# A change to a kernel

A Trainium2 kernel in raw Bass. Each change is traced through the code before it is run; then its result is given, and at the end why.

## The inputs

From the reference program:

~~~python
D_MODEL = 1024
BATCH = 1
SEQ = 512
DEPTH = 1
HEAD_DIM = 64
RWKV_HEADS = 16
RWKV_DIM = RWKV_HEADS * HEAD_DIM
DECAY_LORA = 64
AAA_LORA = 64
GATE_LORA = 160
GN_EPS = HEAD_DIM * 1e-5
RWKV_IN = 3 * RWKV_DIM + DECAY_LORA + AAA_LORA + GATE_LORA
DIL_GROUPS = ((128, 1), (512, 4), (2048, 16))
HEADS_PER_GROUP = 4
ATTN_HEADS = 3 * HEADS_PER_GROUP
ATTN_DIM = ATTN_HEADS * HEAD_DIM
ATTN_OUT_DIM = HEADS_PER_GROUP * HEAD_DIM
IN_SPLITS = (RWKV_DIM, RWKV_DIM, RWKV_DIM, DECAY_LORA, AAA_LORA, GATE_LORA,
             ATTN_DIM, ATTN_DIM, ATTN_DIM, D_MODEL, D_MODEL)
N_IN = RWKV_IN + 3 * ATTN_DIM + 2 * D_MODEL
MEM_LEN = 256
XATTN_HEADS = 4
XATTN_HEAD_DIM = D_MODEL // XATTN_HEADS
FFN_DIM = 4 * D_MODEL
NORM_EPS = 1e-6
DEPTH_2 = 2
F_WIDTH = D_MODEL
F_GROUP_DIM = 128
F_GROUPS = F_WIDTH // F_GROUP_DIM
RET_HEADS = 4
RET_DK = D_MODEL // RET_HEADS
RET_DV = D_MODEL // RET_HEADS
RET_QK = RET_HEADS * RET_DK
RET_V = RET_HEADS * RET_DV
CHUNK = 128
N_MOD = 6
def setup_inputs(seed=0):
    out = dict(first_inputs(seed))
    for name, value in second_inputs(seed + 1).items():
        if name != "x":
            out[name + "_2"] = value
    return out
def setup_inputs(seed=0):
    import zlib
    import numpy as np
    out = dict(_drawn_inputs(seed))
    spreads = {}
    factors = {'norm_mix_g': 3.945,
     'w2': 3.452,
     'a0': 4.133,
     'k_k': 5.35,
     'k_a': 3.173,
     'gn_w': 8.0,
     'gn_b': 8.0,
     'norm_x_g': 8.0,
     'norm_mem_g': 8.0,
     'norm_ffn_g': 3.089,
     'norm1_g_2': 7.319,
     'norm2_g_2': 6.045,
     'conv_b_2': 6.457,
     'final_g_2': 2.843}
    for name, (base, spread) in spreads.items():
        noise = np.random.default_rng([zlib.crc32(name.encode()), seed]).standard_normal(out[name].shape)
        drawn = base * np.exp(spread * noise) if base else spread * noise
        out[name] = __import__('jax').numpy.asarray(drawn.astype(out[name].dtype))
    for name, factor in factors.items():
        out[name] = (out[name] * factor).astype(out[name].dtype)
    return out
~~~

## The kernel

This version passes the check below. Parts that the changes do not touch are left out, as marked.

~~~python
import itertools
from contextlib import ExitStack
import numpy as np
import concourse.bass as bass
from concourse import mybir
P = 128
F32 = mybir.dt.float32
F32R = mybir.dt.float32r
ALU = mybir.AluOpType
ACT = mybir.ActivationFunctionType
AX_X = mybir.AxisListType.X
D = 1024
S = 512
M = 256
KT = D // P
TC = S // P
# ... lines 17 to 24 left out
RING, RAWS = 5, 3
# ... lines 26 to 43 left out
PARAMS = [("g_mix", 8), ("mu", 27), ("w0", 8), ("a0", 8), ("k_k", 8), ("k_a", 8), ("r_k", 8), ("gn_w", 8),
          ("gn_b", 8), ("g_x", 8), ("g_mem", 8), ("g_ffn", 8), ("g_final", 8), ("c", ADA_CHUNKS), ("g_out", 8)]
# ... lines 46 to 49 left out
TABLE = [("ident", 128), ("ones", 128), ("heads", 128), ("centre", 128), ("strict", 64), ("incl", 64), ("level", 6 * 64),
# ... lines 51 to 56 left out
class Plan:
    def __init__(self):
        self.tiles, self.stages, self.source, self.conv, self.splits, self.gates = [], {}, [], [], {}, {}
    def unit(self, *source):
        self.source.append(source)
        return len(self.source) - 1
    def plain(self, name, weight, layer, col, n, row=0, k=KT, src="A1"):
        start, per = len(self.tiles), UNIT // P
        for j in range(n):
            blocks = []
            for i in range(k):
                b = j * k + i
                if b % per == 0:
                    self.unit("blocks", weight, layer, row, col, k, b, min(per, n * k - b))
                blocks.append((len(self.source) - 1, P * (b % per), i))
            self.tiles.append(dict(blocks=blocks, src=src, rows=False))
        self.stages[name] = (start, len(self.tiles))
    def pairs(self, name, one, other, n):
        start = len(self.tiles)
        for j in range(n):
            for weight, layer, col, src in (one, other):
                u = self.unit("blocks", weight, layer, 0, col + P * j, KT, 0, KT)
                self.tiles.append(dict(blocks=[(u, P * i, i) for i in range(KT)], src=src, rows=False))
        self.stages[name] = (start, len(self.tiles))
    def gated(self, name, gate, other, n):
# ... lines 82 to 85 left out
        for which, j in order:
            weight, layer, col, src = (gate, other)[which]
            u = self.unit("blocks", weight, layer, 0, col + P * j, KT, 0, KT)
# ... lines 89 to 92 left out
    def token_major(self, name, weight, layer, col, cols, token_tiles, src="A1"):
        start = len(self.tiles)
        for c0 in range(0, cols, 512):
            w = min(512, cols - c0)
            per = UNIT // w
            us = [self.unit("rows", weight, layer, per * P * q, col + c0, w, per) for q in range(KT // per)]
# ... lines 99 to 104 left out
            self.tiles[t]["bank"] = BANKS - 1
# ... lines 106 to 123 left out
def make_plan():
# ... lines 125 to 138 left out
        p.tiles[t]["bank"] = j % (BANKS - 1)
# ... lines 140 to 152 left out
        p.tiles[t]["bank"] = j
    p.tiles[p.stages["x_q"][0]]["bank"] = 2
    p.split_halves("n_ffn", "A1", "x_q")
    before = "x_out"
# ... lines 157 to 160 left out
        before = f"down{c}"
    for l in range(LAYERS):
# ... lines 163 to 172 left out
        p.gated(f"ret_out{l}", ("w_in_2", l, 6144, "A1"), ("w_ret_2", l, 0, "A2"), 8)
        p.split(f"m{l}", "A1", 8, f"ret_out{l}", 2)
        p.plain(f"out{l}", "w_out_2", l, 0, 8)
        p.split_halves(f"n2_{l}", "A1", f"out{l}")
        before = f"ret_out{l}"
        for c, (a, n) in enumerate(chunks_of(FF2)):
            p.pairs(f"ff_in{l}_{c}", ("ffn_up_2", l, P * a, "A1"), ("ffn_up_2", l, P * (FF2 + a), "A1"), n)
# ... lines 180 to 187 stand in the diff
    tiles, stages, conv, splits = plan.tiles, plan.stages, plan.conv, plan.splits
    n_units = len(plan.source)
    last_block = {}
    for t, T in enumerate(tiles):
        for i, (u, _, _) in enumerate(T["blocks"]):
            last_block[u] = (t, i)
    UNIT_FREE, within = {}, 0
# ... lines 195 to 202 left out
    with ctx:
# ... lines 204 to 206 left out
        def sem(name):
            if name not in sems:
                sems[name] = ctx.enter_context(nc.semaphore(name))
            return sems[name]
        w_raw = sb("w_raw", [P, RAWS, UNIT])
        w_hi = sb("w_hi", [P, RING, UNIT], F32R)
        w_lo = sb("w_lo", [P, RING, UNIT], F32R)
# ... lines 214 to 221 left out
        tmp = sb("tmp", [P, 2, S])
# ... lines 223 to 232 left out
        psum = ctx.enter_context(nc.psum_tensor("bank", [P, 8, 512], F32))
        banks = [psum[:, i, :] for i in range(8)]
# ... lines 235 to 247 left out
        def prm(name, j=0, n=1):
            return params[:, PCOL[name][0] + j:PCOL[name][0] + j + n]
        def tab(name):
            return table[:, TCOL[name][0]:TCOL[name][1]]
        ident, ones, heads, centring, strict, incl, ident_c, reset, quads = (
            tab(n) for n in ("ident", "ones", "heads", "centre", "strict", "incl", "ident_c", "reset", "quads"))
        level = tab("level").rearrange("p (l s) -> p l s", s=CH)
        H = take(KT, S)
# ... lines 256 to 291 left out
        YO = tmp
# ... lines 293 to 328 left out
        HAS_SINE = DFT[:, 896:897]
# ... lines 330 to 377 left out
            return tiles[t]["bank"]
        def evacuated(eng, t):
            eng.wait_ge(sem(f"bank_free{bank_of(t)}"), tiles[t]["use"])
# ... lines 381 to 399 left out
        def units_until(end):
# ... lines 401 to 404 left out
            return max([min(at)] + [u + RING for u in at if at[u] <= end])
# ... lines 406 to 459 left out
        def rsqrt(n):
            return stats[:, n % 2, :]
# ... lines 462 to 479 left out
        def half_cols(h):
            return slice(W2 * h, W2 * (h + 1))
# ... lines 482 to 485 left out
        def spare_slots(name):
            t0, t1 = stages[CLOSED[name]][0] + FULL, stages[CLOSED[name]][1] - 1
            return RING - 1 - tiles[t1]["blocks"][-1][0] + tiles[t0]["blocks"][0][0]
        REQUESTS = [(None, TC)]
        REQUESTS += [(stages["rkv0"][1] - 1, 2 * TC, 3)]
        for p in range(PAIRS):
            last = stages[f"rkv{p + 1}"][1] - 1 if p + 1 < PAIRS else stages["gate_a"][0] + 3
            REQUESTS += [(last, 2 * TC)] * (p > 0) + [(last, 2 * TC, 3)] * (p + 1 < PAIRS)
        REQUESTS += [(stages["gate_a"][1] - 1, 2 * TC)]
        REQUESTS += [(stages["mix_out"][0] + 4, M // P), (stages["mem_k"][0] + 4, TC)] + half_requests("ffn")
        REQUESTS += half_requests("final")
        for l in range(LAYERS):
            if l:
                REQUESTS += half_requests(f"n1_{l}")
            for hd in range(XH):
                before = f"ret_k{l}_{hd + 1}" if hd + 1 < XH else f"ret_g{l}_{hd}"
# ... lines 502 to 507 stand in the diff
            first_up = min(u for u, _, _ in tiles[stages["up0"][0]]["blocks"])
            for u in range(n_units):
                n = u - first_up - 3 - ADA_LATE
                for i in (ada_units(n) if 0 <= n < ADA_SPAN else ()):
                    if i == 0:
                        sp.wait_ge(sem("x_done"), 1)
                    if i >= 4:
                        sp.wait_ge(sem("ada_used"), i - 3)
                    sp.dma_start(ADA_W[:, i % 4, :], ap["ada"][i]).then_inc(sem(f"ada_landed{i % 4}"), 16)
                if u == 2:
                    sp.wait_ge(sem(f"ld_x{len(X_PARTS) - 1}"), 16)
                if u == 3:
                    sp.dma_start(table[:, 256:TTOTAL], ap["table"][:, 256:TTOTAL]).then_inc(sem("ld_masks"), 16)
                    sp.dma_start(DIST, ap["dist"]).then_inc(sem("ld_dist"), 16)
                k = u % RAWS
                if u >= RAWS:
                    low_made(sp, u - RAWS)
                if u == 0:
                    sp.dma_start(params[:, 0:KT], ap["params"][:, 0:KT]).then_inc(sem("ld_gain"), 16)
                sp.dma_start(w_raw[:, k, :], ap["weights"][u]).then_inc(sem(f"w_landed{k}"), 16)
                for i in ((2,), (3, 4))[u] if u < 2 else ():
                    a, b = X_PARTS[i]
                    sp.dma_start(H[:, a:b, :], ap["x"][:, a:b, :]).then_inc(sem(f"ld_x{i}"), 16)
# ... lines 531 to 541 stand in the diff
            def low_weights(end):
                for u in range(done[0], min(end, n_units)):
                    if u in BY_VECTOR:
                        continue
                    k = u % RING
                    pool.wait_ge(sem("w_high" if u else "first_high"), u + 1)
                    if u >= RING:
                        unit_free(pool, u - RING)
                    for c in range(0, UNIT, UNIT // 4):
# ... lines 551 to 553 left out
                        ins = nc.gpsimd.tensor_tensor(w_lo[:, k, cols], w_raw[:, u % RAWS, cols], w_hi[:, k, cols].bitcast(F32),
# ... lines 555 to 558 left out
                done[0] = max(done[0], min(end, n_units))
# ... lines 560 to 563 left out
            for r, (t, cols, *ahead) in enumerate(REQUESTS):
                ahead = ahead[0] if ahead else AHEAD
                low_weights(max(u for u, _, _ in tiles[t]["blocks"]) + 1 + ahead if t is not None else AHEAD)
                pool.wait_ge(sem("stats_ready"), r + 1)
                if r >= 2:
                    pool.wait_ge(sem("spread"), r - 1)
# ... lines 570 to 575 stand in the diff
            def tile(t, first_conv, n=S, only=None, half=None, norm=None, scaled=True):
                T = tiles[t]
                if T["previous"] is not None and not only and half != 1:
                    evacuated(pe, T["previous"])
                if norm and half == 1 and not only:
                    pe.wait_ge(sem("half_taken"), half_tile(norm, t - stages[CLOSED[norm]][0]) + 1)
                cols = slice(0, n) if half is None else half_cols(half)
                late = KT if conv[first_conv][3] == half_cols(0) and half != 0 else 0
                src = acts[T["src"]] if scaled else acts["A2"]
                dst = banks[bank_of(t)]
                for i, (u, col, k) in enumerate(T["blocks"]):
                    if only is not None and i != only:
                        continue
# ... lines 589 to 599 left out
                    s = u % RING
# ... lines 601 to 665 left out
            def spread_half(norm, h):
                if norm == "final":
                    pe.wait_ge(sem("both_inverses"), h + 1)
                spread(banks[7 if h else 4], W2, first=TC // 2 if norm == "final" else 0)
# ... lines 670 to 695 left out
            def spread_residual():
                r = requests[0] - 2
                for c in range(TC):
                    mm = nc.tensor.transpose(banks[6][:, c * P:(c + 1) * P],
                                             rsqrt(r + c // 2)[:, c % 2:c % 2 + 1].to_broadcast([P, P]), ident)
                mm.then_inc(sem("residual_spread"), 1)
            def spread(bank, n=S, first=0):
# ... lines 703 to 705 left out
                for c in range(n // P):
                    mm = nc.tensor.transpose(bank[:, c * P:(c + 1) * P],
                                             rsqrt(r)[:, first + c:first + c + 1].to_broadcast([P, P]), ident)
                mm.then_inc(sem("spread"), 1)
# ... lines 710 to 715 left out
            def stage(name, split, n=S, norm=None, opened=0):
# ... lines 717 to 719 left out
                if norm:
                    sum_last(norm)
                    spread(banks[4])
# ... lines 723 to 725 left out
            def gated_stage(name, one, other, done=0):
                for t in range(stages[name][0] + done, stages[name][1]):
                    tile(t, splits[one if t in plan.gates[name][0] else other][0])
            pe.wait_ge(sem("warm_ready"), 1)
            for _ in range(3):
                nc.tensor.matmul(banks[7][:], tmp[:, 0, 0:P], tmp[:, 0, :], start=True, stop=True)
# ... lines 732 to 745 left out
            spread(banks[4])
# ... lines 747 to 772 left out
            def turn(it):
                pe.wait_ge(sem("att_p"), it + 1)
                pe.wait_ge(sem("att_scored"), min(it + 2, 2 * TC))
                for b, at, w in turned_banks(it):
                    for n in range(at, at + w, P):
                        e, k = divmod(n, att_width(it))
                        mm = nc.tensor.transpose(banks[b][:, n - at:n - at + P], SCS[it % 2][:, e, k:k + P], ident)
# ... lines 780 to 838 left out
            def turned(name, p, src):
                o = start_group(name, p)
                for d in range(NC // 2):
                    mm = nc.tensor.transpose(o[:, 0, P * d:P * (d + 1)], src[:, P * d:P * (d + 1)], ident)
# ... lines 843 to 892 left out
            def side(name, p):
# ... lines 894 to 910 left out
                elif name == "kb":
# ... lines 912 to 916 left out
                    mm.then_inc(sem("spread"), 1)
# ... lines 918 to 922 left out
                else:
                    requests[0] += 1
                    pe.wait_ge(sem("spread"), requests[0])
# ... lines 926 to 946 left out
            for p in range(PAIRS):
                due = KT * sum(len(beside(q)) for q in range(p + 1))
                def pieces(n):
# ... lines 950 to 1041 left out
                pieces(1)
# ... lines 1043 to 1049 left out
                pieces(2)
# ... lines 1051 to 1053 left out
                pieces(1)
                scan_step(b, 2)
                pieces(1)
                scan_step(b, 3)
                pieces(1)
                scan_step(b, 4)
                pieces(1)
                scan_step(b, 5)
                pieces(1)
# ... lines 1063 to 1082 left out
            for i, t in enumerate(range(*stages["mix_out"])):
# ... lines 1084 to 1087 left out
                if i == 4:
                    spread(banks[4], M)
            for i, t in enumerate(range(*stages["mem_k"])):
# ... lines 1091 to 1093 left out
                if i == 5:
                    spread(banks[4])
# ... lines 1096 to 1108 left out
            for hd in range(XH):
# ... lines 1110 to 1131 left out
                for m in range(2):
                    for c in range(TC):
                        mm = nc.tensor.transpose(banks[6 + m][:, c * P:(c + 1) * P], XP[:, c, m * P:(m + 1) * P], ident)
# ... lines 1135 to 1179 left out
            for l in range(LAYERS):
# ... lines 1181 to 1249 left out
                for hd in range(XH):
# ... lines 1251 to 1291 left out
                    spread(banks[6])
# ... lines 1293 to 1297 left out
                for c, _ in enumerate(chunks_of(FF2)):
                    for t in range(stages[f"ff_in{l}_{c}"][0] + (0 if c else 3), stages[f"ff_in{l}_{c}"][1]):
                        tile(t, splits[f"n2_{l}"][0])
                    opening(f"ff_out{l}_{c}", f"ff{l}_{c}", 2)
                    if c < len(chunks_of(FF2)) - 1:
                        for t in range(stages[f"ff_out{l}_{c}"][0] + 2, stages[f"ff_out{l}_{c}"][1]):
                            tile(t, splits[f"ff{l}_{c}"][0])
                    else:
                        closing(f"ff_out{l}_{c}", f"ff{l}_{c}", "out" if l == LAYERS - 1 else f"n1_{l + 1}", 2)
            both_sums("out", 1)
            spread_half("out", 1)
        @block.scalar
        def _(act):
            ahead = [0]
            counts = {}
            def done(ins, signal, wait=False):
                counts[signal] = counts.get(signal, 0) + 1
                ins.then_inc(sem(signal), 1)
                if wait:
                    act.wait_ge(sem(signal), counts[signal])
            def follow(t):
# ... lines 1319 to 1324 left out
            def cast_to(last):
                while ahead[0] <= last:
                    u, k = ahead[0], ahead[0] % RING
                    act.wait_ge(sem(f"w_landed{u % RAWS}"), 16 * (u // RAWS + 1))
                    if u >= RING:
                        unit_free(act, u - RING)
                    nc.scalar.copy(w_hi[:, k, :], w_raw[:, u % RAWS, :]).then_inc(sem("w_high"), 1)
                    ahead[0] += 1
            def take_tile(t, dst, n=S, func=ACT.Copy, scale=1.0, b0=0):
# ... lines 1334 to 1336 left out
                nc.scalar.activation(dst, banks[bank_of(t)][:, 0:n], func, scale=scale).then_inc(
                    sem(f"bank_free{bank_of(t)}"), 1)
            def take_high(t, dst, n=S, scale=1.0):
# ... lines 1340 to 1342 left out
                nc.scalar.activation(dst, banks[bank_of(t)][:, 0:n], ACT.Copy, scale=scale).then_inc(sem("xa_high"), 1)
            def high(q, shift=None, src=None):
# ... lines 1345 to 1350 left out
                o, x = acts[buf][:, 0, j, cols], tmp[:, q % 2, cols] if src is None else src
                ins = nc.scalar.copy(o, x) if shift is None else nc.scalar.activation(o, x, ACT.Identity, bias=shift)
# ... lines 1353 to 1369 left out
            def scaled_square(j, s, cols):
                if s >= 2:
                    act.wait_ge(sem("scaled_sq_used"), s - 1)
                nc.scalar.activation(scaled_squares[:, s % 2, cols], H[:, j, cols], ACT.Square,
                                     scale=prm("g_final", j)).then_inc(sem("scaled_sq_ready"), 1)
            def square_half(name, j, h):
# ... lines 1376 to 1381 left out
                nc.scalar.activation(squares[:, s % 2, half_cols(h)], H[:, j, half_cols(h)], ACT.Square).then_inc(
                    sem("sq_ready"), 1)
                if name == "final":
                    scaled_square(j, s - squares_before(name), half_cols(h))
            def closing(name, following=None):
                t0 = stages[CLOSED[name]][0]
                for j in range(FULL):
                    follow(t0 + j)
                    evacuated(act, t0 + j)
                    square(name, j, H[:, j, :])
# ... lines 1392 to 1412 left out
            for i, (a, b) in enumerate(X_PARTS[0:2]):
                act.dma_start(H[:, a:b, :], ap["x"][:, a:b, :]).then_inc(sem(f"ld_x{i}"), 16)
            act.wait_ge(sem("warm_ready"), 1)
            done(nc.scalar.activation(squares[:, 1, 0:8], tmp[:, 0, 0:8], ACT.Identity), "table_loaded", wait=True)
            act.wait_ge(sem("ld_gain"), 16)
            for j in range(KT):
# ... lines 1419 to 1421 left out
                done(nc.scalar.activation(acts["A2"][:, 0, j, :], H[:, j, :], ACT.Identity, scale=prm("g_mix", j)), "x_high")
                if j == 1:
                    act.wait_ge(sem("w_landed0"), 16)
                    nc.scalar.copy(w_hi[:, 0, UNIT // 2:UNIT], w_raw[:, 0, UNIT // 2:UNIT]).then_inc(sem("w_high"), 1)
# ... lines 1426 to 1428 left out
            for j in range(KT):
                square("mix", j, H[:, j, :])
# ... lines 1431 to 1438 left out
            def take_operand(t):
# ... lines 1440 to 1443 left out
                else:
                    take_tile(t, QK[:, 6 * half + j, :], scale=0.125 if j < 3 else 1.0)
# ... lines 1446 to 1466 left out
            def turned_out(it):
# ... lines 1468 to 1470 left out
                for b, at, w in turned_banks(it):
                    ins = nc.scalar.copy(PT[:, at:at + w], banks[b][:, 0:w])
                done(ins, "att_turned")
            def key_squares(p):
                act.wait_ge(sem("shift_done"), 3 + 3 * p + 2)
                done(nc.scalar.activation(RK, K, ACT.Square, scale=prm("k_k", p)), "rw_kk_sq")
            for it in range(2 * TC):
# ... lines 1478 to 1481 left out
                for e in range(2):
                    x, st = SCS[it % 2][:, e, 0:att_width(it)], att_stat[:, it % 2, :]
                    ins = nc.scalar.activation(x, x, ACT.Exp, bias=st[:, e:e + 1], scale=1.0, accum_out=st[:, 2 + e:3 + e])
                done(ins, "att_exp")
# ... lines 1486 to 1491 left out
            done(nc.scalar.activation(LORA[0:64, :], LORA[0:64, :], ACT.Tanh), "lora_ready")
            key_squares(0)
            turned_out(2 * TC - 1)
            for i in range(2):
                done(nc.scalar.activation(GD[:, i, :], GD[:, i, :], ACT.Sigmoid), "lora_ready")
            def raw(p, i):
                to_raw(stages[f"rkv{p}"][0] + i, 3 + 3 * p + i)
            def decay_sums(p):
                done(nc.scalar.activation(SW, SW, ACT.Copy, bias=0.5, scale=0.5), "rw_sw")
            def half_tanh(name, p, dst, bias):
                side_made(act, name, p)
                nc.scalar.activation(dst, banks[7][:], ACT.Tanh, bias=half_bias[:, bias + p:bias + p + 1],
                                     scale=0.5).then_inc(sem("side_emptied"), 1)
            def key_scales(p):
# ... lines 1506 to 1509 left out
                done(nc.scalar.copy(KEY_SCALES, rsqrt(r).unsqueeze(2).to_broadcast([P, 8, CH])), "key_scales")
            def decays(p, i):
                act.wait_ge(sem("rw_cs"), p + 1)
                dst, src, sign = ((W, CS, 1), (WI, CS, -1), (WX, WX, 1))[i]
                done(nc.scalar.activation(dst, src, ACT.Exp, scale=sign * LOG_DECAY), "rw_w")
            def high_products(p):
                act.wait_ge(sem("rw_rk"), p + 1)
                done(nc.scalar.copy(RKH, RK), "rk_high")
            def high_gate_weights(p):
                act.wait_ge(sem("lw_g_landed"), 16 * (p + 1))
                done(nc.scalar.copy(LW_G_HI, LW_G), "lw_g_high")
# ... lines 1521 to 1527 left out
            done(nc.scalar.copy(GD_HI, GD), "gate_inputs_high")
# ... lines 1529 to 1535 left out
            done(nc.scalar.copy(HEADS_R, heads), "heads_rounded", wait=True)
            high_products(0)
            for p in range(PAIRS):
# ... lines 1539 to 1557 left out
                def next_rates():
                    made(act, "zz", p)
                    z = slot_of("zz", p)
                    nc.scalar.activation(SW, z[:, 0, :], ACT.Tanh, bias=half_bias[:, p + 1:p + 2], scale=0.5)
                    nc.scalar.activation(A_, z[:, 1, :], ACT.Tanh, bias=half_bias[:, 9 + p:10 + p],
                                         scale=0.5).then_inc(sem("rw_emptied_a"), 1)
# ... lines 1564 to 1600 left out
                if p:
                    side_made(act, "zg", p - 1)
                    nc.scalar.copy(GATE, banks[7][:]).then_inc(sem("side_emptied"), 1)
# ... lines 1604 to 1618 left out
                done(nc.scalar.activation(by_token(YSQ.rearrange("p (d h s) -> p d h s", h=2, s=CH)), in_columns("Y", p, CH),
# ... lines 1620 to 1640 left out
            act.dma_start(H, ap["x"]).then_inc(sem("ld_x"), 16)
# ... lines 1642 to 1667 left out
            for j, t in enumerate(range(*stages["mem_k"])):
                for i in range(2 * j, min(2 * j + 2, KT)):
                    evacuated(act, stages["mix_out"][0] + i)
                    square("x", i, H[:, i, :])
# ... lines 1672 to 1689 left out
            def x_query(j):
                take_high(stages["x_q"][0] + j, XQ_HI[:, j % 4, :], scale=1.0 / 16)
# ... lines 1692 to 1694 left out
            for hd in range(XH):
                for c in range(TC):
                    act.wait_ge(sem("x_max"), TC * hd + c - c % 2 + 2)
                    done(nc.scalar.activation(XP[:, c, :], banks[4 + c // 2][:, M * (c % 2):M * (c % 2 + 1)], ACT.Exp,
                                              bias=x_stat[:, c, 0:1], scale=1.0, accum_out=x_stat[:, c, 1:2]), "x_scored")
# ... lines 1700 to 1706 left out
                for m in range(2):
                    done(nc.scalar.copy(XPT_HI[:, m, :], banks[6 + m][:]), "x_turned")
# ... lines 1709 to 1714 left out
            done(nc.scalar.activation(c_act, prm("c", 0, ADA_CHUNKS), ACT.Silu), "c_ready")
# ... lines 1716 to 1736 left out
            for l in range(LAYERS):
                act.dma_start(DFT, ap["dft"]).then_inc(sem("fourier_tables"), 16)
                high_halves(f"n1_{l}", f"n1_{l}" if l else "final", f"fourier_in{l}", shifts_of(l, 0))
                if l == 0:
                    act.wait_ge(sem("residual_spread"), 1)
                    nc.scalar.copy(square_sum[:], banks[6][:]).then_inc(sem("residual_copied"), 1)
                t0 = stages[f"fourier_in{l}"][0]
                for j in range(KT + 2):
# ... lines 1745 to 1748 left out
                    if 1 <= j <= KT:
# ... lines 1750 to 1752 left out
                        done(nc.scalar.copy(PF[:, :, p, CH * i:CH * (i + 1)],
# ... lines 1754 to 1756 left out
                    if j >= 3 and j % 2:
# ... lines 1758 to 1762 left out
                        done(nc.scalar.activation(SINES[:, 1:256], banks[6 + p % 2][:, HALF_WAVES:512], ACT.Copy,
                                                  scale=HAS_SINE), "f_sines")
# ... lines 1765 to 1767 left out
                nc.scalar.copy(NYQUIST[0:KT, HALF_WAVES:S], banks[4][0:KT, 255:0:-1])
                done(nc.scalar.copy(NYQUIST[0:KT, 0:HALF_WAVES], banks[4][0:KT, 0:HALF_WAVES]), "f_last_rows", wait=True)
# ... lines 1770 to 1778 left out
                def take_values(hd):
# ... lines 1780 to 1782 left out
                    for t in range(t0, t0 + TC):
# ... lines 1784 to 1787 left out
                        done(nc.scalar.activation(RV[:, c, :], src, ACT.Copy, scale=-1.0 / 256,
                                                  accum_out=ret_shift[:, c:c + 1]), "ret_meant", wait=True)
                        nc.scalar.activation(RV[:, c, :], src, ACT.Identity, bias=ret_shift[:, c:c + 1]).then_inc(
                            sem(f"bank_free{bank_of(t)}"), 1)
                    evacuated(act, t0 + TC - 1)
                    done(nc.scalar.copy(RV_HI, RV), "ret_high")
                def rotated_high(hd, i, dst, src):
                    act.wait_ge(sem("rotated"), 2 * (XH * l + hd) + i + 1)
                    done(nc.scalar.copy(dst, src), "ret_high")
                for hd in range(XH):
# ... lines 1798 to 1820 left out
                    for i in range(2):
                        act.wait_ge(sem("ret_masked"), TC * n + 2 * i + 2)
                        done(nc.scalar.copy(RP_HI[:, i], RP[:, 2 * i:2 * i + 2, :]), "ret_high")
                    follow(ahead_tiles[1])
                    for d in range(2):
                        act.wait_ge(sem("ret_y"), 2 * n + d + 1)
                        done(nc.scalar.activation(ROT[:, 2 + d, :], banks[6 + d][:], ACT.Square), "ret_sq")
                    for d in range(2):
                        done(nc.scalar.copy(RY[:, d, :], banks[6 + d][:]), "ret_copied")
# ... lines 1830 to 1844 left out
                for c, (a, n) in enumerate(chunks_of(FF2)):
                    t0 = stages[f"ff_in{l}_{c}"][0]
                    q = splits[f"ff{l}_{c}"][0]
                    for j in range(n):
# ... lines 1849 to 1854 left out
                        done(nc.scalar.activation(CONV[:, i % 2, 0, :], CONV[:, i % 2, 0, :], ACT.Gelu), "gelu")
# ... lines 1856 to 1860 left out
                        for t in range(t0, t0 + 8):
                            follow(t)
                    elif l < LAYERS - 1:
                        closing(f"n1_{l + 1}", f"fourier_in{l + 1}")
                    else:
                        closing("out")
# ... lines 1867 to 1872 stand in the diff
            V_ = nc.vector
            def do(ins, signal="vector_step", value=None):
                if value is None:
                    value = counts[signal] = counts.get(signal, 0) + 1
                ins.then_inc(sem(signal), 1)
                dve.wait_ge(sem(signal), value)
            def take_tile(t, make_op):
                tile_done(dve, t)
                do(make_op(banks[bank_of(t)]), f"bank_free{bank_of(t)}", tiles[t]["use"])
            def take_low(t, dst, high, n=S, scale=None):
                counts["xa_high"] = counts.get("xa_high", 0) + 1
                dve.wait_ge(sem("xa_high"), counts["xa_high"])
                if scale is None:
                    take_tile(t, lambda b: V_.tensor_tensor(dst, b[:, 0:n], high.bitcast(F32), ALU.subtract))
                else:
                    take_tile(t, lambda b: V_.scalar_tensor_tensor(dst, b[:, 0:n], scale, high.bitcast(F32), ALU.mult,
                                                                   ALU.subtract))
            def low(q, shift=None, src=None):
# ... lines 1891 to 1895 left out
                x = tmp[:, q % 2, cols] if src is None else src
# ... lines 1897 to 1900 left out
            def low_weights(u):
                k = u % RING
                dve.wait_ge(sem("w_high"), u + 1)
                unit_free(dve, u - RING)
                do(V_.tensor_tensor(w_lo[:, k, :], w_raw[:, u % RAWS, :], w_hi[:, k, :].bitcast(F32), ALU.subtract), "w_low_vector")
            def split_all(split, make_op, shifts=None, weights={}, beside=lambda j: None):
                q0, q1 = splits[split]
                for q in range(q0, q1):
                    make_op(q - q0, tmp[:, q % 2, :])
# ... lines 1910 to 1915 left out
            def statistic(src, count, cols, eps):
                r = counts.get("stats_ready", 0)
                if r >= 2:
                    dve.wait_ge(sem("spread"), r - 1)
                if eps is None:
                    do(V_.tensor_scalar(rsqrt(r)[:, 0:cols], src, count, None, ALU.max), "stats_ready")
                else:
                    do(V_.tensor_scalar(rsqrt(r)[:, 0:cols], src, 1.0 / count, eps, ALU.mult, ALU.add), "stats_ready")
            def spread_out():
                dve.wait_ge(sem("spread"), counts["stats_ready"])
# ... lines 1926 to 1931 left out
            def add_half_squares(name, j, h):
                s = half_square(name, j, h)
                dve.wait_ge(sem("sq_ready"), s + 1)
                o = square_sum[:, half_cols(h)]
                do(V_.tensor_tensor(o, o, squares[:, s % 2, half_cols(h)], ALU.add), "sq_used", s + 1)
                if name == "final":
                    add_scaled(s - squares_before(name), half_cols(h))
# ... lines 1939 to 1942 left out
            def final_statistic(h):
                dve.wait_ge(sem("scaled_sq_used"), FULL + TAIL * (h + 1))
                r, c0 = counts["stats_ready"], TC // 2 * h
                dve.wait_ge(sem("spread"), r - 1)
                one, two = rsqrt(r)[:, 0:TC // 2], rsqrt(r)[:, TC // 2:TC]
# ... lines 1948 to 1957 left out
            def spread_of(name):
                if name == "final":
                    r = counts["stats_ready"] - 1
                    dve.wait_ge(sem("inverse_ready"), r + 1)
                    one, two = rsqrt(r)[:, 0:TC // 2], rsqrt(r)[:, TC // 2:TC]
                    do(V_.tensor_tensor(two, two, one, ALU.mult), "both_inverses")
                spread_out()
            def add_half(name, j, h, scale):
                t = stages[CLOSED[name]][0] + j
                x, y = H[:, j, half_cols(h)], banks[bank_of(t)][:, half_cols(h)]
# ... lines 1968 to 1971 left out
                ins = (V_.tensor_tensor(x, x, y, ALU.add) if scale is None else
                       V_.scalar_tensor_tensor(x, y, scale, x, ALU.mult, ALU.add))
                do(ins, *((f"bank_free{bank_of(t)}", tiles[t]["use"]) if h else ("half_taken", half_tile(name, j) + 1)))
            def closing(name, scale, behind=lambda j: None):
                t0 = stages[CLOSED[name]][0]
                for j in range(FULL + 1):
# ... lines 1978 to 1981 left out
                    if j < FULL:
                        add_to_h(t0 + j, j, scale(j))
                    else:
                        add_half(name, FULL, 0, scale(FULL))
                    behind(j)
                for j in range(FULL + 1, KT):
                    add_half_squares(name, j - 1, 0)
                    add_half(name, j, 0, scale(j))
                half_statistic(name, 0)
                add_half(name, FULL, 1, scale(FULL))
                spread_of(name)
            def last_half(name, i, scale):
                for j in range(FULL + 1, KT):
                    if i == LATE_AT[j - FULL - 1]:
                        add_half_squares(name, j - 1, 1)
                        add_half(name, j, 1, scale(j))
# ... lines 1998 to 2003 left out
            def split_halves(split, name, scale, gain, shifts=None):
# ... lines 2005 to 2010 left out
                for i in range(2 * KT):
                    if i == KT:
                        lows(i)
                    last_half(name, i, scale)
# ... lines 2015 to 2017 left out
                    do(V_.scalar_tensor_tensor(tmp[:, (q0 + i) % 2, half_cols(h)], H[:, j, half_cols(h)], gain(j),
# ... lines 2019 to 2028 left out
            def add_to_h(t, j, scale=None):
                if scale is None:
                    take_tile(t, lambda b: V_.tensor_tensor(H[:, j, :], H[:, j, :], b[:], ALU.add))
                else:
                    take_tile(t, lambda b: V_.scalar_tensor_tensor(H[:, j, :], b[:], scale, H[:, j, :], ALU.mult,
                                                                   ALU.add))
            do(V_.memset(tmp[:, 0, :], 0.0), "warm_ready")
# ... lines 2036 to 2038 left out
            for j in range(KT):
                dve.wait_ge(sem("x_high"), j + 1)
                do(V_.scalar_tensor_tensor(acts["A2"][:, 1, j, :], H[:, j, :], prm("g_mix", j),
# ... lines 2042 to 2045 left out
            def normalised(j, d):
                scaled_by(d, H[:, j, :], prm("g_mix", j), "tmp_ready")
# ... lines 2048 to 2052 left out
            def query_or_key(scale):
                i = taken[0]
                taken[0] += 1
                take_tile(stages["qk0"][0] + i, lambda b: V_.scalar_tensor_tensor(
                    QK[:, i, :], b[:], scale, square_sum[:], ALU.mult, ALU.mult))
# ... lines 2058 to 2062 left out
            do(V_.tensor_scalar(half_k_a, prm("k_a", 0, KT), 0.5, None, ALU.mult))
            do(V_.tensor_scalar(rest_k_a, half_k_a, -1.0, 1.0, ALU.mult, ALU.add))
            do(V_.tensor_scalar(half_bias, prm("w0", 0, 16), 0.5, None, ALU.mult), "rw_zeroed")
# ... lines 2066 to 2070 left out
            def mixed(i, mu, dst):
                do(V_.scalar_tensor_tensor(dst, DIFF, prm("mu", mu), RAW[:, i % 2, 8:8 + S], ALU.mult, ALU.add), "shift_done")
# ... lines 2073 to 2100 left out
            for it in range(2 * TC):
# ... lines 2102 to 2123 left out
                if it == TC + 1:
                    dve.wait_ge(sem("att_y"), TC)
                    do(V_.tensor_copy(tmp[:, q_attn % 2, :], banks[7][:]), "tmp_ready")
# ... lines 2127 to 2130 left out
            do(V_.tensor_copy(tmp[:, (q_attn + 1) % 2, :], banks[7][:]), "tmp_ready")
            def mask(m):
                return m.unsqueeze(1).unsqueeze(1).to_broadcast([P, 2, 4, CH])
# ... lines 2134 to 2140 left out
            def key_statistic(p):
# ... lines 2142 to 2146 left out
                if r >= 2:
                    dve.wait_ge(sem("spread"), r - 1)
                do(V_.tensor_scalar(rsqrt(r), banks[7 if p else 4][:, 0:8], 1e-24, None, ALU.max), "stats_ready")
# ... lines 2150 to 2206 left out
                do(V_.tensor_tensor(y, y, rsqrt(r - 1).unsqueeze(2).to_broadcast([P, 8, CH]), ALU.mult), "spread", r)
# ... lines 2208 to 2346 left out
            def attention_out(j0, j1):
                for j in range(j0, j1):
# ... lines 2349 to 2358 left out
            for j in range(PAIRS):
                if j < PAIRS - 1:
                    do(V_.tensor_copy(tmp[:, (q + j) % 2, :], YB[:, j, :]), "tmp_ready")
# ... lines 2362 to 2369 left out
            def gated_pairs(name, first, j0=0, j1=KT):
                for j in range(j0, j1):
# ... lines 2372 to 2381 left out
            for j, t in enumerate(range(*stages["rwkv_out"])):
                evacuated(dve, stages["gate_r"][0] + j)
                take_tile(t, lambda b: V_.tensor_tensor(GATES[:, j, :], GATES[:, j, :], b[:], ALU.mult))
                do(V_.tensor_tensor(tmp[:, (q + j) % 2, :], MERGED[:, j, :], GATES[:, j, :], ALU.add), "tmp_ready")
# ... lines 2386 to 2389 left out
            for i in range(KT):
                if i == 4:
                    inverse_deviation("mem", M)
                for j in (range(2 * (i - 4), 2 * (i - 4) + 2) if i >= 4 else ()):
                    q = splits["n_mem"][0] + j
                    scaled_by(tmp[:, q % 2, 0:M], MEM[:, j, :], prm("g_mem", j), "tmp_ready", M)
# ... lines 2396 to 2407 left out
            def query_low(j):
                take_low(stages["x_q"][0] + j, XQ_LO[:, j % 4, :], XQ_HI[:, j % 4, :], scale=1.0 / 16)
# ... lines 2410 to 2422 left out
            split_all("n_x", lambda j, d: scaled_by(d, H[:, j, :], prm("g_x", j), "tmp_ready"),
# ... lines 2424 to 2428 left out
            for hd in range(XH):
# ... lines 2430 to 2447 left out
                for d in range(2):
                    q = splits["x_o"][0] + 2 * hd + d
                    do(V_.tensor_copy(tmp[:, q % 2, :], banks[6 + d][:]), "tmp_ready")
# ... lines 2451 to 2454 left out
            split_halves("n_ffn", "ffn", lambda j: None, lambda j: prm("g_ffn", j))
# ... lines 2456 to 2468 left out
            for c, _ in enumerate(chunks_of(FF1)):
# ... lines 2470 to 2476 left out
                def behind(j):
                    modulate(16 * c + 8 + j)
                    if 16 * c + 8 + j == ADA_SPAN + ADA_LATE + 2:
                        dve.wait_ge(sem("ada_summed"), ADA_BLOCKS)
                        for l in range(LAYERS):
                            do(V_.tensor_tensor(mods[:, ADA * l:ADA * (l + 1)], banks[6][:, ADA * l:ADA * (l + 1)],
                                                prm(f"ada_b{l}", 0, ADA), ALU.add))
                            for i in range(2):
                                do(V_.scalar_tensor_tensor(scaled[:, 16 * l + 8 * i:16 * l + 8 * i + 8],
                                                           mods[:, ADA * l + 24 * i + 8:ADA * l + 24 * i + 16], 1.0,
                                                           prm(f"norm{i + 1}_{l}", 0, 8), ALU.add, ALU.mult))
                        do(V_.tensor_tensor(both_gains, scaled[:, 0:KT], prm("g_final", 0, KT), ALU.mult))
# ... lines 2489 to 2494 left out
            for l in range(LAYERS):
# ... lines 2496 to 2514 left out
                def unfold(p):
                    q = splits[f"fourier{l}"][0] + p
                    b, d, m = banks[6 + p % 2][:, 0:HALF_WAVES], tmp[:, q % 2, :], MIRRORED[:, p, :]
# ... lines 2518 to 2523 left out
                for j in range(KT + 2):
                    if j < KT:
                        fold(j)
                        if l == 0:
                            dve.wait_ge(sem("residual_copied"), 1)
                            do(V_.scalar_tensor_tensor(H[:, j, :], H[:, j, :], prm("g_final", j), square_sum[:], ALU.mult,
# ... lines 2530 to 2562 left out
                for hd in range(XH):
# ... lines 2564 to 2585 left out
                    for d in range(2):
                        q = splits[f"ret{l}"][0] + 2 * hd + d
                        do(V_.tensor_tensor(tmp[:, q % 2, :], RY[:, d, :], banks[6][:], ALU.mult), "tmp_ready")
# ... lines 2589 to 2592 left out
                for j0, j1 in ((0, KT - 2), (KT - 2, KT - 1), (KT - 1, KT)):
                    gated_pairs(f"ret_out{l}", False, j0, j1)
                    for j in range(j0, j1):
# ... lines 2596 to 2600 left out
                for c, (a, n_hidden) in enumerate(chunks_of(FF2)):
                    t0 = stages[f"ff_in{l}_{c}"][0]
                    def gated(j, d):
                        i = FF2 * l + a + j
                        for half in range(2):
                            evacuated(dve, t0 + 2 * j + half)
                            raw, o, col = FRAW[:, half, :], CONV[:, i % 2, half, :], FF2 * half + a + j
                            do(V_.tensor_scalar(o, raw[:, 7:7 + S], prm(f"conv0_{l}", col), prm(f"conv_b{l}", col),
                                                ALU.mult, ALU.add))
                            do(V_.scalar_tensor_tensor(o, raw[:, 8:8 + S], prm(f"conv1_{l}", col), o, ALU.mult, ALU.add))
                            do(V_.scalar_tensor_tensor(o, raw[:, 9:9 + S], prm(f"conv2_{l}", col), o, ALU.mult, ALU.add),
# ... lines 2612 to 2614 left out
                    split_all(f"ff{l}_{c}", gated)
                    if c == len(chunks_of(FF2)) - 1:
                        closing("out" if l == LAYERS - 1 else f"n1_{l + 1}", lambda j: mod(5, j))
                    else:
                        for j in range(KT):
                            add_to_h(stages[f"ff_out{l}_{c}"][0] + j, j, mod(5, j))
# ... lines 2621 to 2626 stand in the diff
    f = np.float32
    i = np.arange(P)
    tables = {}
    head, pos = i // CH, i % CH
    same = head[:, None] == head[None, :]
    tables["ident"] = np.eye(P)
# ... lines 2633 to 2681 left out
def lay_out(inputs, plan):
# ... lines 2683 to 2697 left out
    weights = np.zeros((len(plan.source), P, UNIT), f)
    for u, src in enumerate(plan.source):
# ... lines 2700 to 2719 left out
    vec = {"g_mix": x["norm_mix_g"], "mu": pad_to(x["shift_mu"][:, thrice], 27 * P), "w0": x["w0"], "a0": x["a0"],
           "k_k": x["k_k"], "k_a": x["k_a"], "r_k": x["r_k"], "gn_w": x["gn_w"], "gn_b": x["gn_b"],
           "g_x": x["norm_x_g"], "g_mem": x["norm_mem_g"], "g_ffn": x["norm_ffn_g"], "g_final": x["norm_final_g"],
           "c": np.tile(x["c_2"].reshape(ADA_CHUNKS, ADA_ROWS), (1, ADA_GROUPS)), "g_out": x["final_g_2"]}
# ... lines 2724 to 2746 left out
~~~

## The check

Each version is built for the chip and then run in the instruction-level simulator with its race detector on. The run must end, and the outputs must be finite and agree with the reference within bounds. A version can fail by a data race, a semaphore race, a deadlock, NaN or inf, wrong values, a read of memory that it has not written, or a refusal by the build. The simulator fills memory that was never written with NaN and refuses most reads of bytes that still belong to an earlier tile.

## Change 1, to the kernel above

~~~diff
--- before.py
+++ after.py
@@ -180,8 +180,6 @@
             p.split(f"ff{l}_{c}", "A2", n, before)
             p.plain(f"ff_out{l}_{c}", "ffn_down_2", l, 0, 8, row=P * a, k=n, src="A2")
             before = f"ff_out{l}_{c}"
-    while len(p.source) % RING:
-        p.unit("none")
     p.place()
     return p
 def build_program(nc, plan, ap, out):
@@ -502,6 +500,8 @@
                 REQUESTS += [(stages[before][1] - 1, TC, AHEAD + (hd + 1 == XH))]
             REQUESTS += half_requests(f"n2_{l}")
         REQUESTS += half_requests("out")
+        POOL_FROM = 5
+        LAST_INVERSE = tmp[:, 0, half_cols(0)]
         X_PARTS = [(0, 1), (1, 2), (2, 4), (4, 6), (6, 8)]
         @block.sync
         def _(sp):
@@ -531,11 +531,12 @@
                 if u == 2:
                     sp.dma_start(table[:, 0:256], ap["table"][:, 0:256]).then_inc(sem("ld_table"), 16)
                     sp.dma_start(params[:, KT:PTOTAL], ap["params"][:, KT:PTOTAL]).then_inc(sem("ld_params"), 16)
-            pieces = [(0, 0, 4), (0, 4, 8), (1, 0, 2), (1, 2, 4), (1, 4, 6), (1, 6, 8)]
+            pieces = [(0, 0, 4), (0, 4, 8), (1, 0, 2), (1, 2, 4), (1, 4, POOL_FROM)]
             for h, j0, j1 in pieces:
                 sp.wait_ge(sem("y_done"), KT * h + j1)
                 sp.dma_start(out[:, j0:j1, half_cols(h)], H[:, j0:j1, half_cols(h)]).then_inc(sem("stored"), 16)
             sp.wait_ge(sem("stored"), 16 * len(pieces))
+            sp.wait_ge(sem("stored_last"), 16 * 2)
         @block.gpsimd
         def _(pool):
             done = [0]
@@ -570,6 +571,10 @@
                 x = rsqrt(r)[:, 0:cols]
                 nc.gpsimd.tensor_tensor(x, x, exponent[:, 0:cols], ALU.pow).then_inc(sem("inverse_ready"), 1)
             low_weights(n_units)
+            pool.wait_ge(sem("inverse_copied"), 1)
+            for j in range(POOL_FROM, KT):
+                x = H[:, j, half_cols(1)]
+                nc.gpsimd.tensor_tensor(x, x, LAST_INVERSE, ALU.mult).then_inc(sem("y_done_pool"), 1)
         @block.tensor
         def _(pe):
             seen = {"low": 0, "weights": 0}
@@ -1867,6 +1872,15 @@
                         for j in range(FULL + 1, KT):
                             square_half("out", j, 1)
                         follow(len(tiles) - 1)
+            for j in range(POOL_FROM, KT):
+                x = H[:, j, half_cols(1)]
+                done(nc.scalar.activation(x, x, ACT.Identity, scale=prm("g_out", j)), "y_gained")
+            act.wait_ge(sem("spread"), len(REQUESTS))
+            act.wait_ge(sem("y_gained"), KT - POOL_FROM)
+            nc.scalar.copy(LAST_INVERSE, banks[7][:, half_cols(0)]).then_inc(sem("inverse_copied"), 1)
+            for j0, j1 in ((POOL_FROM, KT - 1), (KT - 1, KT)):
+                act.wait_ge(sem("y_done_pool"), j1 - POOL_FROM)
+                act.dma_start(out[:, j0:j1, half_cols(1)], H[:, j0:j1, half_cols(1)]).then_inc(sem("stored_last"), 16)
         @block.vector
         def _(dve):
             counts = {}
@@ -2621,6 +2635,8 @@
             for i in range(2 * KT):
                 last_half("out", i, lambda j: mod(5, j))
                 h, j = divmod(i, KT)
+                if h and j >= POOL_FROM:
+                    continue
                 x = H[:, j, half_cols(h)]
                 do(V_.scalar_tensor_tensor(x, x, prm("g_out", j), half_inverse(h), ALU.mult, ALU.mult), "y_done")
 def constant_arrays():
~~~

### Trace

1. The diff, hunk by hunk.
 - Plan: removes the padding of `p.source` to a multiple of `RING` (5), so `n_units` may shrink.
 - Constants: `POOL_FROM = 5`, and `LAST_INVERSE = tmp[:, 0, half_cols(0)]`, a [128, 256] fp32 SBUF view.
 - Sync: the last store pieces become `(1, 4, 5)`, and a wait for `stored_last` at 32 is added.
 - GpSimd: after `low_weights(n_units)` it waits for `inverse_copied`, multiplies `H[:, 5..7, half 1]` by `LAST_INVERSE` and increments `y_done_pool`.
 - Scalar: gains on the same slices (`y_gained`), waits on `spread` and `y_gained`, a copy of `banks[7][:, 0:256]`, and two stores.
 - Vector: skips h = 1, j = 5, 6, 7 in the final loop.

2. Padding. Does anything need `n_units % 5 == 0`? Slots are `u % RING` and `u % RAWS`, which work for any count. Sync loads units 0 to `n_units - 1`. At `u >= RAWS` it waits for `u - RAWS`, and the casts wait for `unit_free(u - RING)`, which names an earlier unit that tiles use. A padding unit is in no tile's `blocks`, so `last_block` never held one and PE never waited for one. Cast targets come from the units that tiles use, and `follow` looks a few units further. The line that clips this to `n_units - 1` is left out. So a target beyond the end arises neither before nor after the change. Both `low_weights(n_units)` and the load loop follow the new count, and `lay_out` sizes the array by `len(plan.source)`. No printed line needs the multiple.

3. Vector's count of `y_done`. Trips i = 0..7 give h = 0 and eight increments. Trips i = 8..12 give j = 0..4 and reach 13. Trips 13..15 skip after `last_half`, which still runs. Sync asks 4, 8, 8+2 = 10, 12, 8+5 = 13. The last value is met exactly. `stored` reaches 16 × 5 = 80, the new `len(pieces)`.

4. `H[:, 5..7, half 1]` before Scalar's in-place gain. The earlier writer is Vector: `add_to_h` for full tiles and `add_half(name, j, 1, ...)` for the late ones. Could Scalar multiply before Vector adds? Just before the new code Scalar runs `square_half("out", j, 1)` up to j = 7, which reads the same half. Its wait lines are left out, but that read needs the add complete, and j = 7 comes last. Full tiles pass `evacuated(act, t0 + j)` before their squares. So the additions are observed on this queue. The square reads H and the later activation writes it; the Trainium skill's PSUM page describes ScalarE's queue as strict FIFO, and the square streams its input ahead of the next instruction. Squares go to `squares`, so PE's sums do not read H. Vector no longer touches these slices, since its h = 1 output trips end at j = 4.

5. Read after write on Scalar and GpSimd. The three gains increment `y_gained`; Scalar waits for 3 before the copy that increments `inverse_copied`. GpSimd waits for that copy, so it has both the gained H and `LAST_INVERSE`. Each GpSimd multiply covers one disjoint slice and reads no result of another, so the lack of a barrier between its cores does not matter. Both operands are SBUF; the PSUM value is staged by Scalar, respecting GpSimd's lack of a PSUM port.

6. `spread`. Each request gives one increment, by PE or by Vector's `"spread", r` path. The last is `spread_half("out", 1)`, which calls `spread(banks[7], W2)` and writes columns 0 to 255 in two transposes, with the increment on the second. `REQUESTS` ends with `half_requests("out")`, and GpSimd serves each entry at `stats_ready >= r + 1`, so the final value is `len(REQUESTS)`. `half_cols(0)` is 0:W2, the columns written. The residual transposes use `residual_spread` and do not disturb the count.

7. Is `tmp[:, 0, 0:256]` free? Its last users are the last feed-forward split: Vector writes tmp, Scalar's `high` reads it, Vector's `low` reads it. Those lows feed PE's `ff_out` tiles, whose banks Vector adds into H before Scalar's final squares. The chain low → matmul → add → square → copy orders the overwrite. The closing and the output loop write H, not tmp.

8. Bank 7. Scalar reads `banks[7][:, 0:256]` after `spread`. Does Vector read it at the same time? `half_inverse` is left out; its use at h = 1 may read bank 7 directly, which the need for `LAST_INVERSE` makes plausible. Then trips 8..12 and Scalar's copy are two reads that no semaphore orders. The PSUM page warns that on silicon even ScalarE-read with VectorE-read on one bank and quadrant raises a collision. As a conflict on bytes, neither side writes, and both follow PE's write through `spread`. No later PE write to bank 7 is printed. This remains a hazard that only a bank-level read/read check would report.

9. Deadlock. GpSimd serves every request, including the last `pow`, before waiting for `inverse_copied`. PE's last spread needs that `pow`, not the new work. Scalar's waits need PE and itself, then `y_done_pool` 2 and 3 from GpSimd. Sync's final wait needs 32 from two Scalar stores. No cycle appears.

10. Stores. Scalar's first store covers j = 5, 6 after `y_done_pool` 2, the second j = 7 after 3. With Sync's pieces they cover half 1 exactly: 0..4, 5..6, 7. The two DMAs share `stored_last`, but the only wait is for the full 32. Scalar's store reads H and nothing writes it later.

11. Values. Both the old and the new form compute `(x * g_out) * inverse`, and the copy and multiplies are fp32. The result is unchanged to rounding.

12. Weighing. The riskiest access on bytes is GpSimd's multiply of H, closed by `act.wait_ge(sem("y_gained"), KT - POOL_FROM)` ahead of `inverse_copied`. The one remaining risk is the unordered pair of reads on bank 7, which would be reported as a bank conflict if at all. The counts, coverage and orders otherwise close, so the forecast is a pass with that reservation.

Verdict before the run: it passes the check (chance of passing: 66 in 100).

### Result

The version failed with a data race.

~~~text
PsumBankConflict: PSUM bank conflict (core 0): Activation READ(bank) and the earlier DVE READ(bank) both use PSUM bank 7, partitions 0-31, and nothing orders them: the earlier instruction is DVE instruction #2152 and engine Activation is only synchronized with DVE instructions through #2149.
Prior Instruction I-33406 : DVE TensorScalarPtr wait:S[spread]>=39 out=[dt.float32@arena_set+256:[[20128, 128], [1, 256]]] in=[dt.float32@arena_set+256:[[20128, 128], [1, 256]], dt.float32@params_set+155:[[643, 128], [1, 1]], dt.float32@bank_set+3584:[[4096, 128], [1, 256]]] op0=AluOpType.mult reverse0=False op1=AluOpType.mult reverse1=False apply_transpose=False is_tensor_scalar_addr=False is_scalar_tensor_tensor=True is_tensor_tensor_scan=False negate_second_output=False  update:S[y_done]++1
Current Instruction I-27496 : ACT TensorCopy wait:S[y_gained]>=3 out=[dt.float32@tmp_set:[[1024, 128], [1, 256]]] in=[dt.float32@bank_set+3584:[[4096, 128], [1, 256]]]  update:S[inverse_copied]++1
Prior Instruction Traceback:
  File
~~~

## Trying a fix

Step 8 found it: DVE #2152 (TensorScalarPtr, `y_done`) and Activation's TensorCopy (`inverse_copied`) both read bank 7 after `spread`; Activation knows DVE only through #2149. Vector's half-1 outputs must wait for `inverse_copied`; making Scalar wait for `y_done` would delay GpSimd's share.

~~~diff
--- before.py
+++ after.py
@@ -2636,4 +2636,6 @@
                 last_half("out", i, lambda j: mod(5, j))
                 h, j = divmod(i, KT)
+                if i == KT:
+                    dve.wait_ge(sem("inverse_copied"), 1)
                 if h and j >= POOL_FROM:
                     continue
~~~

The wait stands before Vector's first half-1 output, so all five of its bank 7 reads follow Scalar's copy. It stands after `last_half` at `i == KT`; the additions and the statistic that the copy needs are likely emitted by then, because that output itself needs the spread. The new risk is a deadlock if one comes later. A hidden fault in the GpSimd or store tail is possible, but its waits look complete. Chance of passing: 88 in 100.

The patched version passed the check.

The run confirms that no conflict on bank 7 and no deadlock remains; the patched version was not run on a chip. The patch cures the fault: Scalar's read now precedes Vector's five. It gives up any overlap of Vector's half-1 outputs with Scalar's three gains and copy. Its place rested on a guess at left-out lines about the additions and the statistic, and the run, which ended, agrees with it.

## Why change 1 failed

The deciding rule is in the Trainium skill's PSUM page: two different engines that access one bank and quadrant at the same time collide, reads against reads included. That page measured ScalarE-read with VectorE-read raising `PSUM_COLLISION`, with mostly wrong data, so an overlap would harm a chip run. Both readers followed PE's write through `spread`, which orders neither against the other. Before change 1 Scalar had no such copy.

The trace in hindsight. Step 8 found the pair, then set it aside: "As a conflict on bytes, neither side writes", left as a matter for "a bank-level read/read check". It had just cited the page that says such reads collide. The waits before the copy were in print, and neither follows Vector's `y_done` reads. That Vector reads bank 7 at h = 1 was likely before the run, since `spread_half("out", 1)` calls `spread` on `banks[7]`, but `half_inverse` is left out of the print; the message confirms it. Step 12 then ranked this open hazard below a pass.

Step 4 leaned on queue FIFO and streaming for Scalar's square and the in-place gain. FIFO issue is not completion; what the runs show is that no fault is reported there, and the patched version keeps those lines. The counts of 13 for `y_done`, 80 for `stored` and 32 for `stored_last` agree with the printed lines.

To carry over. When a change gives a second engine an access to a PSUM bank, list every other engine's access to that bank × quadrant, reads included, and require an order by semaphores between them, or a different bank or quadrant. A shared wait on the producer does not order the two readers.
